# A change to a kernel

A Trainium2 kernel in Tile for eight cores. Each change is traced through the code before it is run; then its result is given, and at the end why.

## The inputs

From the reference program:

~~~python
D_MODEL = 1024
BATCH = 1
SEQ = 512
DEPTH = 1
HEAD_DIM = 64
N_HEADS_SB = 8
N_HEADS_DIL = 8
D_SB = N_HEADS_SB * HEAD_DIM
D_DIL = N_HEADS_DIL * HEAD_DIM
D_MIX = D_SB + D_DIL
D_FF = 2816
DIL_CONFIGS = ((128, 1), (512, 4), (2048, 16))
BLOCK = 128
N_BUCKETS = 32
MAX_DISTANCE = 2048
N_MOD = 9
EPS = 1e-6
NEG_INF = -1e30
kernel_name = 'hybrid_stickbreak_dilated_macaron_adaln'
_drawn_inputs = setup_float32
def setup_float32(seed: int = 0) -> dict:
    key = jax.random.key(0)
    ks = jax.random.split(key, 20)
    f32 = jnp.float32
    def nrm(k, shape, scale):
        return jax.random.normal(k, shape, f32) * scale
    def gain(k, shape):
        return 1.0 + 0.05 * jax.random.normal(k, shape, f32)
    L, D = DEPTH, D_MODEL
    return {
        'x': nrm(ks[0], (BATCH, SEQ, D), 1.0),
        'c': nrm(ks[1], (BATCH, D), 1.0),
        'w_ada': nrm(ks[2], (L, D, N_MOD * D), 0.5 * D ** -0.5),
        'b_ada': nrm(ks[3], (L, N_MOD * D), 0.02),
        'g_ffn1': gain(ks[4], (L, D)),
        'w1_gate': nrm(ks[5], (L, D, D_FF), D ** -0.5),
        'w1_up': nrm(ks[6], (L, D, D_FF), D ** -0.5),
        'w1_down': nrm(ks[7], (L, D_FF, D), D_FF ** -0.5),
        'g_mix': gain(ks[8], (L, D)),
        'w_in': nrm(ks[9], (L, D, 3 * D_MIX), D ** -0.5),
        'g_sb_out': gain(ks[10], (L, N_HEADS_SB, HEAD_DIM)),
        'g_dil_out': gain(ks[11], (L, N_HEADS_DIL, HEAD_DIM)),
        'w_out': nrm(ks[12], (L, D_MIX, D), D_MIX ** -0.5),
        'rel_bias': nrm(ks[13], (N_BUCKETS, N_HEADS_DIL), 0.5),
        'g_ffn2': gain(ks[14], (L, D)),
        'w2_gate': nrm(ks[15], (L, D, D_FF), D ** -0.5),
        'w2_up': nrm(ks[16], (L, D, D_FF), D ** -0.5),
        'w2_down': nrm(ks[17], (L, D_FF, D), D_FF ** -0.5),
        'g_final': gain(ks[18], (D,)),
    }
def setup_float32(seed=0):
    import zlib
    import numpy as np
    out = dict(_drawn_inputs(seed))
    spreads = {}
    factors = {'g_ffn1': 7.683, 'g_mix': 3.881, 'g_sb_out': 26.643, 'g_dil_out': 26.973, 'g_ffn2': 7.951}
    for name, (base, spread) in spreads.items():
        noise = np.random.default_rng([zlib.crc32(name.encode()), seed]).standard_normal(out[name].shape)
        drawn = base * np.exp(spread * noise) if base else spread * noise
        out[name] = jnp.asarray(drawn.astype(out[name].dtype))
    for name, factor in factors.items():
        out[name] = (out[name] * factor).astype(out[name].dtype)
    return out
def setup_inputs():
    return {k: jnp.asarray(v).astype(jnp.bfloat16) for k, v in setup_float32(0).items()}
~~~

## The kernel

This version passes the check below. Parts that the changes do not touch are left out, as marked.

~~~python
import math
import numpy as np
import ml_dtypes
import concourse.bass as bass
from concourse import mybir
BF = mybir.dt.bfloat16
HF = mybir.dt.float16
F32 = mybir.dt.float32
I32 = mybir.dt.int32
AF = mybir.ActivationFunctionType
ALU = mybir.AluOpType
AX = mybir.AxisListType
CORES = ("core_a", "core_b", "hbm")
RG = [list(range(8))]
P = 128
D = 1024
KC = D // P
S = 512
TH = 256
TO = 32
FF = 352
FT = ((0, 128), (128, 128), (256, 96))
EPS = 1e-6
G_CUT = -80.0
SP_CUT = 40.0
NEG = -1e9
ACT_SCALE = 2.0 ** -5
N_BUCKETS = 32
MAX_DISTANCE = 2048
# ... lines 30 to 42 left out
def _bucket(n):
    max_exact = N_BUCKETS // 2
    nf = np.maximum(n, 1).astype(np.float32)
    large = max_exact + (
        np.log(nf / max_exact) / math.log(MAX_DISTANCE / max_exact) * (N_BUCKETS - max_exact)
    ).astype(np.int32)
    large = np.minimum(large, N_BUCKETS - 1)
    return np.where(n < max_exact, n, large).astype(np.int32)
def _mult(n):
    m = (n <= 128).astype(np.int32) + (n % 4 == 0) + (n % 16 == 0)
    return np.where(n >= 0, m, 0)
# ... lines 54 to 56 left out
    ident = (p == q).astype(np.float32)
# ... lines 58 to 63 left out
    mult = _mult(u - p)
# ... lines 65 to 71 left out
def kernel(tc, ins, outs):
    nc = tc.nc
    E = mybir.EngineType
    with tc.manual_schedule(engines={E.PE, E.Activation, E.DVE, E.Pool, E.SP}):
        _emit(tc, nc, ins, outs)
def _emit(tc, nc, ins, outs):
    big_np, onehot_np = _constants()
    big_d = nc.inline_tensor(big_np, name="k_big")
    onehot_d = nc.inline_tensor(onehot_np, name="k_onehot")
    out = outs[0][0]
    with (
        tc.sbuf_pool(name="sb", bufs=1) as sb,
        tc.tile_pool(name="dr", bufs=1, space=bass.MemoryType.DRAM) as dr,
        tc.psum_pool(name="ps", bufs=1) as ps,
    ):
        BUFS = {"mm": 3, "at": 4, "st": 1}
        def T(shape, dt, name, tag=None):
            return sb.tile(shape, dt, name=name, tag=tag or name)
        def PS(name, tag, dt=F32, shape=(P, 512)):
            return ps.tile(list(shape), dt, name=name, tag=tag, bufs=BUFS[tag])
        def bc(ap, shape, axis):
            return ap.unsqueeze(axis).to_broadcast(shape)
        def gate(dst, src):
            nc.gpsimd.tensor_copy(dst, src)
        def gather(dst, src, stream):
            with tc.collective(replica_groups=RG, shared_outs=[dst], sems=1, stream=stream) as cc:
                (r,) = cc.sems
                n = cc.remote_dma_broadcast_einops(dst, src, remote_sem=r, repeat="R p f -> S p R f")
                cc.wait_inc(r, n, acquire=[dst])
        def alltoall(dst, src, stream):
            with tc.collective(replica_groups=RG, shared_outs=[dst], sems=1, stream=stream) as cc:
                (r,) = cc.sems
                n = cc.remote_dma_broadcast_einops(dst, src, remote_sem=r, rearrange="R p S f -> S p R f")
                cc.wait_inc(r, n, acquire=[dst])
        c_sb = T([P, 1], BF, "c_sb")
        wa = [T([P, n * D], BF, "wa%d" % i) for i, n in enumerate((2, 3, 4))]
        big = T([P, 2 * P], BF, "big")
        big2 = T([P, 6 * P + S], BF, "big2")
        warm = T([P, 512], BF, "warm")
        xin = [T([P, 2, D], BF, "xin%d" % h) for h in range(2)]
        xt = T([2 * TO, D], BF, "xt")
        prm = T([104, P], BF, "prm")
        w1g = T([P, KC, FF], BF, "w1g")
        w1u = T([P, KC, FF], BF, "w1u")
        w1d = T([P, 3, D], BF, "w1d")
# ... lines 117 to 129 left out
        nc.vector.memset(rb[N_BUCKETS:N_BUCKETS + 1, :], 1.0)
        def load_gu(dst, name, lo=0, hi=KC):
            nc.sync.dma_start(out=dst[:, lo:hi], in_=ins[name][0].rearrange("(c p) f -> p c f", p=P)[:, lo:hi])
        def load_down(dst, name):
            nc.sync.dma_start(out=dst[:, 0:2, :], in_=ins[name][0][0:256, :].rearrange("(c p) d -> p c d", p=P))
            nc.sync.dma_start(out=dst[0:96, 2, :], in_=ins[name][0][256:352, :])
        nc.gpsimd.memset(warm[:], 0.0)
        nc.scalar.dma_start(out=xin[0][:, 0, :], in_=ins["x"][0][0:P, :])
        nc.scalar.dma_start(out=prm[0:72, :], in_=ins["b_ada"][0].rearrange("(r p) -> r p", p=P))
        nc.scalar.dma_start(out=prm[72:80, :], in_=ins["g_ffn1"][0].rearrange("(r p) -> r p", p=P))
        nc.scalar.preload_act_table_set("natural_log_exp_and_others")
        nc.sync.dma_start(out=c_sb[:], in_=ins["c"].rearrange("a p -> p a"))
        nc.sync.dma_start(out=wa[0][:], in_=ins["w_ada"][0][:, 0:2 * D])
        nc.sync.dma_start(out=xin[0][:, 1, :], in_=ins["x"][0][P:2 * P, :])
        nc.sync.dma_start(out=big[:], in_=big_d[:, 0:2 * P])
        load_gu(w1g, "w1_gate", 0, 4)
        nc.sync.dma_start(out=prm[80:88, :], in_=ins["g_mix"][0].rearrange("(r p) -> r p", p=P))
        nc.sync.dma_start(out=prm[88:96, :], in_=ins["g_ffn2"][0].rearrange("(r p) -> r p", p=P))
        nc.sync.dma_start(out=prm[96:104, :], in_=ins["g_final"].rearrange("(r p) -> r p", p=P))
        def warmup(n):
            pw = PS("pw", "mm")
            for _ in range(n):
                nc.tensor.matmul(pw[:], lhsT=warm[:, 0:P], rhs=warm[:], start=True, stop=True)
        ident = big[:, 0:128]
        ones = big[:, 128:256]
        flip = big2[:, 0:128]
        later = big2[:, 128:256]
# ... lines 157 to 160 left out
        mult = big2[:, 768:768 + S]
# ... lines 162 to 164 left out
        G = T([P, 3, KC], F32, "G")
        def ada_mm(lo, hi, name, srcs):
            n = hi - lo
            pm = PS("ada_" + name, "at")
            for j in range(n):
                w, jj = srcs(j)
                nc.tensor.matmul(
                    pm[:, j:j + 1], lhsT=w[:, jj * P:(jj + 1) * P], rhs=c_act[:], start=True, stop=True
                )
            part = T([P, n], F32, "part_" + name)
            nc.vector.tensor_copy(part[:], pm[:, 0:n])
            allp = T([P, 8, n], F32, "allp_" + name)
            gather(allp[:], part[:], "c")
            return allp, part[0:1, 0:1]
        def ada_sum(lo, hi, allp):
            nc.vector.tensor_reduce(
                out=mod[:, lo:hi], in_=allp[:].rearrange("p r j -> p j r"), axis=AX.X, op=ALU.add
            )
            nc.vector.tensor_tensor(out=mod[:, lo:hi], in0=mod[:, lo:hi], in1=prmT[:, lo:hi], op=ALU.add)
        def derive_A(i):
            nc.vector.scalar_tensor_tensor(
                out=Am[:, i, :], in0=mod[:, (3 * i + 1) * 8:(3 * i + 2) * 8], scalar=1.0,
                in1=prmT[:, 72 + 8 * i:80 + 8 * i], op0=ALU.add, op1=ALU.mult,
            )
        def derive_G(i):
            nc.vector.tensor_scalar(
                out=G[:, i, :], in0=mod[:, (3 * i + 2) * 8:(3 * i + 3) * 8], scalar1=(1.0 if i == 1 else 0.5 / ACT_SCALE),
                scalar2=None, op0=ALU.mult,
            )
        def Bm(i):
            return mod[:, (3 * i) * 8:(3 * i + 1) * 8]
        c_e = T([P, 1], F32, "c_e")
        c_act = T([P, 1], HF, "c_act")
        nc.scalar.activation(c_e[:], c_sb[:], AF.Exp, scale=-1.0)
        nc.vector.tensor_scalar(out=c_e[:], in0=c_e[:], scalar1=1.0, scalar2=None, op0=ALU.add)
        nc.vector.reciprocal(c_e[:], c_e[:])
        nc.vector.tensor_tensor(out=c_act[:], in0=c_sb[:], in1=c_e[:], op=ALU.mult)
        warmup(6)
        allp1 = ada_mm(0, 16, "a", lambda j: (wa[0], j))
        gate(w1g[0:1, 4, 0:1], allp1[1])
        load_gu(w1g, "w1_gate", 4, 8)
        load_gu(w1u, "w1_up")
        nc.sync.dma_start(out=xin[1][:], in_=ins["x"][0][TH:S, :].rearrange("(a p) d -> p a d", p=P))
        load_down(w1d, "w1_down")
        nc.sync.dma_start(out=wa[1][:], in_=ins["w_ada"][0][:, 2 * D:5 * D])
        pid_sp = nc.sync.partition_id()
        for h in range(2):
            nc.sync.dma_start(
                out=xt[h * TO:(h + 1) * TO, :], in_=ins["x"][0][bass.ds(pid_sp * TO + h * TH, TO), :]
            )
        nc.sync.dma_start(out=onehot[:], in_=onehot_d[:, :])
        nc.sync.dma_start(out=rb[0:N_BUCKETS, :], in_=ins["rel_bias"][:, bass.ds(pid_sp, 1)])
        allp1 = allp1[0]
        h1 = [T([P, KC, TH], HF, "h1_%d" % h) for h in range(2)]
        def first_stats(h):
            ss = T([P, 2], F32, "ss%d" % h)
            sp_ = T([P, 2], F32, "ssp%d" % h)
            junk = T([P, D], BF, "junk")
            junk2 = T([P, D], BF, "junk2")
            def on_dve(a, lo, hi, acc):
                v = xin[h][:, a, lo:hi]
                nc.vector.scalar_tensor_tensor(
                    out=junk2[:, lo:hi], in0=v, scalar=1.0, in1=v, op0=ALU.mult, op1=ALU.mult, accum_out=acc
                )
            nc.scalar.activation(junk[:], xin[h][:, 0, :], AF.Square, accum_out=ss[:, 0:1])
            on_dve(1, 0, 512, sp_[:, 0:1])
            nc.scalar.activation(junk[:, 512:D], xin[h][:, 1, 512:D], AF.Square, accum_out=sp_[:, 1:2])
            nc.vector.tensor_tensor(out=ss[:, 1:2], in0=sp_[:, 0:1], in1=sp_[:, 1:2], op=ALU.add)
            nc.scalar.activation(ss[:], ss[:], AF.Ln, scale=1.0 / D, bias=eps_t[:])
            nc.scalar.activation(ss[:], ss[:], AF.Exp, scale=-0.5)
            return ss
        def first_diag(h, ss):
            dg = T([P, 2, P], HF, "dg%d" % h)
            for a in range(2):
                nc.vector.tensor_scalar(
                    out=dg[:, a, :], in0=ident, scalar1=ss[:, a:a + 1], scalar2=None, op0=ALU.mult
                )
            return dg
        def first_norm(h, dg, dps):
            for dp in dps:
                px = PS("px%d" % h, "at")
                for ci in range(2):
                    k = 2 * dp + ci
                    for a in range(2):
                        nc.tensor.matmul(
                            px[:, ci * TH + a * P:ci * TH + (a + 1) * P], lhsT=xin[h][:, a, k * P:(k + 1) * P],
                            rhs=dg[:, a, :], start=(ci == 0 and a == 0), stop=True, skip_group_check=True,
                        )
                for ci in range(2):
                    k = 2 * dp + ci
                    src = px[:, ci * TH:(ci + 1) * TH]
                    if ci == 0:
                        nc.vector.tensor_scalar(
                            out=h1[h][:, k, :], in0=src, scalar1=Am[:, 0, k:k + 1], scalar2=Bm(0)[:, k:k + 1],
                            op0=ALU.mult, op1=ALU.add,
                        )
                    else:
                        nc.scalar.activation(
                            h1[h][:, k, :], src, AF.Identity, scale=Am[:, 0, k:k + 1], bias=Bm(0)[:, k:k + 1]
                        )
        pp = PS("pp", "at", BF, (P, 104))
        nc.tensor.transpose(pp[:, 0:80], prm[0:80, :], ident[0:80, 0:80])
        ss0 = first_stats(0)
        nc.vector.tensor_copy(prmT[:, 0:80], pp[:, 0:80])
        warmup(2)
        ada_sum(0, 16, allp1)
        derive_A(0)
        dg0 = first_diag(0, ss0)
        first_norm(0, dg0, range(4))
        xr = [T([P, KC, TO], BF, "x0_%d" % h) for h in range(2)]
        def own_x():
            px = PS("px", "at", BF, (P, KC, 2 * TO))
            for k in range(KC):
                nc.tensor.transpose(px[:, k, :], xt[:, k * P:(k + 1) * P], ident[0:2 * TO, 0:2 * TO])
            for h in range(2):
                nc.scalar.copy(xr[h][:], px[:, :, h * TO:(h + 1) * TO])
            pp = PS("pp2", "at", BF, (P, 104))
            nc.tensor.transpose(pp[:], prm[:], ident[0:104, 0:104])
            nc.vector.tensor_copy(prmT[:, 80:104], pp[:, 80:104])
        def rsqrt_mean(sq, pq, tag):
            for k in range(KC):
                nc.tensor.matmul(
                    pq, lhsT=ones, rhs=sq[:, k, :], start=(k == 0), stop=(k == KC - 1), skip_group_check=True
                )
            ln = T([P, TO], F32, "ln_" + tag)
            nc.scalar.activation(ln[:], pq, AF.Ln, scale=1.0 / D, bias=eps_t[:])
            rs = T([P, TO], F32, "rs_" + tag)
            nc.scalar.activation(rs[:], ln[:], AF.Exp, scale=-0.5)
            return rs
        def evac(Y, pd, dp, gcols):
            if gcols is None:
                dst = Y[:].rearrange("p s (c t) -> p c s t", t=TO)[:, 2 * dp:2 * dp + 2]
                src = pd[:].rearrange("p (c s t) -> p c s t", c=2, t=TO)
                for ci in range(2):
                    if ci == 0:
                        nc.vector.tensor_copy(dst[:, ci], src[:, ci])
                    else:
                        nc.scalar.copy(dst[:, ci], src[:, ci])
                return
            for ci in range(2):
                k = 2 * dp + ci
                dst = Y[:, :, k * TO:(k + 1) * TO]
                src = pd[:, ci * TH:(ci + 1) * TH].rearrange("p (s t) -> p s t", t=TO)
                if ci == 0:
                    nc.vector.tensor_scalar(out=dst, in0=src, scalar1=gcols[:, k:k + 1], scalar2=None, op0=ALU.mult)
                else:
                    nc.scalar.activation(dst, src, AF.Identity, scale=gcols[:, k:k + 1])
        def ffn(res, rhs, wg, wu, wd, h, gcols, tag):
            acts = [None] * 3
            gv = [T([P, TH], F32, "gv%d%d" % (fi, h)) for fi in range(3)]
            ex = [T([P, TH], F32, "ex%d%d" % (fi, h)) for fi in range(3)]
            def gate_mm(fi):
                f0, fn = FT[fi]
                pg = PS("pg_" + tag, "mm")
                for k in range(KC):
                    nc.tensor.matmul(
# ... lines 321 to 329 left out
            def silu(fi):
                e = ex[fi][0:FT[fi][1], :]
                nc.vector.scalar_tensor_tensor(
                    out=e, in0=gv[fi][0:FT[fi][1], :], scalar=ACT_SCALE, in1=e, op0=ALU.mult, op1=ALU.mult
                )
            def up_mm(fi):
                f0, fn = FT[fi]
                pu = PS("pu_" + tag, "mm")
                for k in range(KC):
                    nc.tensor.matmul(
                        pu[0:fn, 0:TH], lhsT=wu[:, k, f0:f0 + fn], rhs=rhs(k), start=(k == 0), stop=(k == KC - 1)
                    )
                ac = T([P, TH], HF, "ac%d%d" % (fi, h))
                nc.vector.tensor_tensor(out=ac[0:fn, :], in0=pu[0:fn, 0:TH], in1=ex[fi][0:fn, :], op=ALU.mult)
                acts[fi] = ac
# ... lines 345 to 349 left out
            gate_mm(2)
            yield "g2"
            silu(1)
            up_mm(0)
            yield "u0"
            silu(2)
            up_mm(1)
            yield "u1"
            up_mm(2)
            yield "u2"
            Y = T([P, 8, KC * TO], HF, "Y_" + tag, "Y%d" % h)
            def down(pd, k, fi, first):
                f0, fn = FT[fi]
                nc.tensor.matmul(
                    pd[:, (k % 2) * TH:(k % 2 + 1) * TH], lhsT=wd[0:fn, fi, k * P:(k + 1) * P],
                    rhs=acts[fi][0:fn, :], start=first, stop=(fi == 2), skip_group_check=True,
                )
            pds = [PS("pd_" + tag, "mm") for _ in range(2)]
            for dp in range(2):
                for ci in range(2):
                    for fi in range(2):
                        down(pds[dp], 2 * dp + ci, fi, ci == 0 and fi == 0)
            yield "d01"
            for dp in range(2):
                for ci in range(2):
                    down(pds[dp], 2 * dp + ci, 2, False)
                evac(Y, pds[dp], dp, gcols)
            yield "d01b"
            for dp in range(2, 4):
                pd = PS("pd_" + tag, "mm")
                for ci in range(2):
                    for fi in range(3):
                        down(pd, 2 * dp + ci, fi, ci == 0 and fi == 0)
                evac(Y, pd, dp, gcols)
                yield "d%d" % dp
            RY = T([P, 8, KC * TO], HF, "RY_" + tag, "RY%d" % h)
            alltoall(RY[:], Y[:], h)
            res[h] = RY
            sent[h] = Y
            yield "send"
        def owner(RY, xres, gcols, tag):
            st = PS("st_" + tag, "st")
            for r in range(8):
                nc.tensor.matmul(
                    st[:, 0:TH], lhsT=ident, rhs=RY[:, r, :], start=(r == 0),
                    stop=(r == 7 and gcols is not None), skip_group_check=True,
                )
            val = st[:, 0:TH].rearrange("p (c t) -> p c t", t=TO)
            if gcols is None:
                nc.tensor.matmul(
                    st[:, 0:TH], lhsT=ident, rhs=xres[:].rearrange("p c t -> p (c t)"), start=False, stop=True,
                    skip_group_check=True,
                )
            else:
                xf = T([P, KC, TO], F32, "xf_" + tag)
                nc.vector.tensor_tensor(out=xf[:], in0=val, in1=bc(gcols, [P, KC, TO], 2), op=ALU.mult)
                nc.vector.tensor_tensor(out=xf[:], in0=xf[:], in1=xres[:], op=ALU.add)
                val = xf[:]
            return val, st[:, TH:TH + TO]
        def renorm(resx, resH, RYs, xs, i, h, gcols, tag):
            val, pq = owner(RYs[h], xs[h], gcols, tag)
            sq = T([P, KC, TO], BF, "sq_" + tag)
            nc.scalar.activation(sq[:], val, AF.Square)
            xA = T([P, KC, TO], F32, "xA%d" % h)
            nc.vector.tensor_tensor(out=xA[:], in0=val, in1=bc(Am[:, i, :], [P, KC, TO], 2), op=ALU.mult)
            xnew = T([P, KC, TO], HF, "xr_" + tag)
            nc.vector.tensor_copy(xnew[:], val)
            resx[h] = xnew
            yield "x"
            rs = rsqrt_mean(sq, pq, tag)
            nc.vector.tensor_tensor(out=xA[:], in0=xA[:], in1=bc(rs[:], [P, KC, TO], 1), op=ALU.mult)
            hh = T([P, KC, TO], HF, "hh_" + tag)
            nc.vector.tensor_tensor(out=hh[:], in0=xA[:], in1=bc(Bm(i), [P, KC, TO], 2), op=ALU.add)
            H = T([P, 8, KC * TO], HF, "H_" + tag, "H%d" % h)
            gather(H[:], hh[:].rearrange("p c t -> p (c t)"), h)
            resH[h] = H
            yield "h"
        def chunks(H):
            v = H[:].rearrange("p r (c t) -> p c r t", t=TO)
            return lambda k: v[:, k]
        qT = T([P, S], HF, "qT")
        kT = T([P, S], HF, "kT")
        vS = T([P, 4, 64], BF, "vS")
        vD = T([P, 4, 64], BF, "vD")
        BT = T([P, S], BF, "BT")
        BQ = T([P, S], BF, "BQ")
        gcolf = T([P, 1], F32, "gcolf")
        frow = T([1, 1280], BF, "frow")
        def tables_mm():
            for lo, hi in ((0, 512), (512, 1024), (1024, 1280)):
                pf = PS("pf", "at")
                nc.tensor.matmul(pf[0:1, 0:hi - lo], lhsT=rb[:], rhs=onehot[:, lo:hi], start=True, stop=True)
                nc.scalar.copy(frow[:, lo:hi], pf[0:1, 0:hi - lo])
        def tables_dma():
            nc.vector.tensor_copy(gcolf[:], gcol[:])
            fd = dr.tile([1, 1280], BF, name="fd", tag="fd")
            nc.sync.dma_start(out=fd[:], in_=frow[:])
            f0 = fd[:, :]
            nc.sync.dma_start(out=BT[:], in_=bass.AP(tensor=f0.tensor, offset=f0.offset, ap=[[1, P], [1, S]]))
            nc.sync.dma_start(out=BQ[:], in_=bass.AP(tensor=f0.tensor, offset=f0.offset + 640, ap=[[1, P], [1, S]]))
        def strips(h):
            res, bank, col = [], 0, 0
            for j in range(2 * h + 2):
                q0 = max(2 * h, j)
                n = P * (2 * h + 2 - q0)
                if col + n > 512:
                    bank, col = bank + 1, 0
                res.append((bank, col, j, q0, n))
                col += n
            return res
        def mixer(res, Hs, h):
            hk = chunks(Hs[h])
            acc = dict(stop=False, skip_group_check=True)
            def proj(b):
                pq = PS("qkv%d" % h, "mm")
                for k in range(KC):
                    nc.tensor.matmul(
                        pq[:, 0:TH], lhsT=win[:, k, b:b + 2, :].rearrange("p b e -> p (b e)"), rhs=hk(k),
                        start=(k == 0), stop=(k == KC - 1),
                    )
                return pq
# ... lines 471 to 483 left out
            for bb in range(nb):
                z = PS("z%d" % h, "at")
                first = True
                for (b, c, j, q0, n) in st:
                    if b != bb:
                        continue
                    nc.tensor.matmul(
                        z[:, c:c + n], lhsT=kT[0:64, j * P:(j + 1) * P], rhs=qT[0:64, q0 * P:q0 * P + n],
                        start=first, **acc,
                    )
                    first = False
                    if q0 == j:
                        nc.tensor.matmul(z[:, c:c + P], lhsT=ident, rhs=causal, start=False, **acc)
                zs.append(z)
            azs = []
            for bb in reversed(range(nb)):
                w = width[bb]
                az = T([P, 512], F32, "az%d" % bb)
                nc.vector.tensor_scalar(
                    out=az[:, 0:w], in0=zs[bb][:, 0:w], scalar1=SP_CUT, scalar2=None, op0=ALU.min
                )
                nc.scalar.activation(az[:, 0:w], az[:, 0:w], AF.Exp)
                nc.scalar.activation(az[:, 0:w], az[:, 0:w], AF.Ln, bias=1.0)
                azs.insert(0, az)
            yield "z"
            pvt = PS("pvt", "mm", BF, (P, 2, P))
            for b in range(2):
                nc.tensor.transpose(pvt[:, b, :], vT[:, b * P:(b + 1) * P], ident)
            dm = T([P, 2, P], BF, "dm%d" % h)
            for qi in range(2):
                i = 2 * h + qi
                n = P * (i + 1)
                zq = PS("zq%d" % h, "at")
                nc.tensor.matmul(
                    zq[:, 0:n], lhsT=qT[64:128, i * P:(i + 1) * P], rhs=kT[64:128, 0:n], start=True, stop=False
                )
                nc.tensor.matmul(zq[:, 0:n], lhsT=flip, rhs=BQ[:, S - n:S], start=False, stop=True)
# ... lines 521 to 524 left out
                )
            yield "max"
            spf, abf = [None] * nb, [None] * nb
            for bb in reversed(range(nb)):
                w = width[bb]
                sb_ = T([P, 512], BF, "sb%d" % bb)
                nc.vector.tensor_tensor(out=sb_[:, 0:w], in0=azs[bb][:, 0:w], in1=zs[bb][:, 0:w], op=ALU.max)
                spf[bb] = sb_
            for bb in reversed(range(nb)):
                w = width[bb]
                ab = T([P, 512], BF, "ab%d" % bb)
                nc.vector.tensor_tensor(out=ab[:, 0:w], in0=azs[bb][:, 0:w], in1=zs[bb][:, 0:w], op=ALU.subtract)
                nc.gpsimd.tensor_scalar(out=ab[:, 0:w], in0=ab[:, 0:w], scalar1=0.0, scalar2=None, op0=ALU.max)
                abf[bb] = ab
            nc.vector.tensor_copy(vS[:, 2 * h:2 * h + 2, :], pvt[:, :, 0:64])
            nc.vector.tensor_copy(vD[:, 2 * h:2 * h + 2, :], pvt[:, :, 64:128])
            yield "sp"
            es = []
            dmf = dm[:].rearrange("p a b -> p (a b)")
            for bb in range(nb):
                zt = PS("zt%d" % h, "at")
                first = True
                for (b, c, j, q0, n) in st:
                    if b != bb:
                        continue
# ... lines 550 to 612 left out
            pss = PS("pss%d" % h, "at")
            nc.tensor.matmul(pss[:, 0:TH], lhsT=heads, rhs=sq[:], start=True, stop=False)
            nc.tensor.matmul(pss[:, 0:TH], lhsT=ident[64:128, :], rhs=ed[64:128, :], start=False, stop=True)
            nf = T([P, TH], F32, "nf")
            nc.scalar.activation(nf[:], pss[:, 0:TH], AF.Ln, bias=eps_h[:])
            nc.scalar.activation(nf[:], nf[:], AF.Exp, scale=-0.5)
            onT = T([P, TH], BF, "onT%d" % h)
            nc.vector.scalar_tensor_tensor(
                out=onT[:], in0=o[:, 0:TH], scalar=gcolf[:], in1=nf[:], op0=ALU.mult, op1=ALU.mult
            )
            yield "on"
            Y = T([P, 8, KC * TO], HF, "Y_mx%d" % h, "Y%d" % h)
            for dp in range(4):
                pd = PS("pd_mx%d" % h, "mm")
                for ci in range(2):
                    k = 2 * dp + ci
                    nc.tensor.matmul(
                        pd[:, ci * TH:(ci + 1) * TH], lhsT=wo[:, k * P:(k + 1) * P], rhs=onT[:], start=(ci == 0),
                        stop=True, skip_group_check=True,
                    )
                evac(Y, pd, dp, G[:, 1, :])
            RY = T([P, 8, KC * TO], HF, "RY_mx%d" % h, "RY%d" % h)
            alltoall(RY[:], Y[:], h)
            res[h] = RY
            yield "out"
        def final(RYs, xs, h):
            val, pq = owner(RYs[h], xs[h], None, "fin%d" % h)
            sq = T([P, KC, TO], BF, "sq_fin%d" % h)
            nc.scalar.activation(sq[:], val, AF.Square)
            xg = T([P, KC, TO], F32, "xg%d" % h)
            nc.vector.tensor_tensor(out=xg[:], in0=val, in1=bc(prmT[:, 96:104], [P, KC, TO], 2), op=ALU.mult)
            yield "x"
            rs = rsqrt_mean(sq, pq, "fin%d" % h)
            of = T([P, 2, 4, TO], BF, "of%d" % h)
            nc.vector.tensor_tensor(
                out=of[:].rearrange("p a c t -> p c a t"),
                in0=xg[:].rearrange("p (c a) t -> p c a t", a=2),
                in1=rs[:].unsqueeze(1).unsqueeze(1).to_broadcast([P, 4, 2, TO]), op=ALU.mult,
            )
            yield "n"
            pt = PS("pt%d" % h, "at", BF, (P, 2, P))
            for cc in range(2):
                nc.tensor.transpose(pt[:, cc, :], of[:, cc].rearrange("p c t -> p (c t)"), ident)
            ot = T([P, 2 * P], BF, "ot%d" % h)
            nc.vector.tensor_copy(ot[:], pt[:].rearrange("p a b -> p (a b)"))
            FO = T([P, 8, 2 * P], BF, "FO%d" % h)
            gather(FO[:], ot[:], h)
            yield "t"
            for c in range(4):
                eng = nc.sync if c % 2 == 0 else nc.scalar
                dst = out[h * TH:(h + 1) * TH, c * 2 * P:(c + 1) * 2 * P].rearrange("(r t) d -> t r d", t=TO)
                eng.dma_start(out=dst, in_=FO[c * TO:(c + 1) * TO, :, :])
            yield "o"
        sent = [None] * 2
        RY1, RYm, RY2 = [None] * 2, [None] * 2, [None] * 2
        x2, x3, H2, H3 = [None] * 2, [None] * 2, [None] * 2, [None] * 2
        def run(g, *names):
            for n in names:
                got = next(g)
                assert got == n, (got, n)
        f1 = [ffn(RY1, lambda k, h=h: h1[h][:, k, :], w1g, w1u, w1d, h, (None, G[:, 0, :])[h], "f1%d" % h) for h in range(2)]
        run(f1[0], "g0", "g1", "g2", "u0")
        ss1 = first_stats(1)
        run(f1[0], "u1")
        dg1 = first_diag(1, ss1)
        run(f1[0], "u2")
        first_norm(1, dg1, range(2))
        run(f1[0], "d01")
        first_norm(1, dg1, range(2, 4))
        run(f1[0], "d01b", "d2", "d3", "send")
        allp2, part2 = ada_mm(16, 40, "b", lambda j: (wa[1], j))
        gate(win[0:1, 0, 0, 0:1], part2)
        gate(big2[0:1, 0:1], part2)
        for b, src_b in enumerate((0, 3, 1, 4, 2, 5)):
            nc.sync.dma_start(
                out=win[:, :, b, :],
                in_=ins["w_in"][0].rearrange("(c p) f -> p c f", p=P)[:, :, bass.ds(pid_sp * 64 + src_b * 512, 64)],
            )
        nc.sync.dma_start(out=gcol[0:64, :], in_=ins["g_sb_out"][0].rearrange("a d -> d a"))
        nc.sync.dma_start(out=gcol[64:128, :], in_=ins["g_dil_out"][0].rearrange("a d -> d a"))
        nc.sync.dma_start(out=big2[:], in_=big_d[:, 2 * P:])
        run(f1[1], "g0", "g1", "g2")
# ... lines 695 to 697 left out
        derive_A(1)
        rA = renorm(x2, H2, RY1, xr, 1, 0, G[:, 0, :], "m0")
        run(rA, "x")
        run(f1[1], "u0")
        run(rA, "h")
        run(f1[1], "u1")
        tables_mm()
        run(f1[1], "u2")
        tables_dma()
        run(f1[1], "d01", "d01b", "d2", "d3", "send")
        gate(wa[2][0:1, 0:1], sent[1][0:1, 7, 255:256])
        nc.sync.dma_start(out=wa[2][:], in_=ins["w_ada"][0][:, 5 * D:9 * D])
        for b in range(2):
            nc.sync.dma_start(out=wo[b * 64:(b + 1) * 64, :], in_=ins["w_out"][0][bass.ds(pid_sp * 64 + b * 512, 64), :])
        mA = mixer(RYm, H2, 0)
        run(mA, "qk", "v", "z", "max")
        rB = renorm(x2, H2, RY1, xr, 1, 1, None, "m1")
        run(rB, "x")
        run(mA, "sp")
        run(rB, "h")
        run(mA, "e")
        allp3, _ = ada_mm(40, 72, "c", lambda j: (wa[2], j))
        run(mA, "w")
        gate(w2g[0:1, 0, 0:1], x2[1][0:1, 0, 0:1])
        load_gu(w2g, "w2_gate")
        ada_sum(40, 72, allp3)
        derive_G(1)
        derive_A(2)
        derive_G(2)
        run(mA, "pvd", "pv", "on", "out")
        gate(w2u[0:1, 0, 0:1], H2[1][0:1, 0, 0:1])
        load_gu(w2u, "w2_up")
        gate(w2d[0:1, 0, 0:1], H2[1][0:1, 0, 0:1])
        load_down(w2d, "w2_down")
        mB = mixer(RYm, H2, 1)
        run(mB, "qk", "v", "z", "max")
        rA = renorm(x3, H3, RYm, x2, 2, 0, None, "g0")
        run(mB, "sp")
        run(rA, "x")
        run(mB, "e")
        run(rA, "h")
        run(mB, "w")
        f2 = [None, None]
        f2[0] = ffn(RY2, chunks(H3[0]), w2g, w2u, w2d, 0, G[:, 2, :], "f20")
        run(mB, "pvd", "pv", "on")
        run(mB, "out")
        run(f2[0], "g0", "g1", "g2")
        rB = renorm(x3, H3, RYm, x2, 2, 1, None, "g1")
        run(rB, "x")
        run(f2[0], "u0")
        run(rB, "h")
        run(f2[0], "u1", "u2", "d01", "d01b", "d2", "d3", "send")
        f2[1] = ffn(RY2, chunks(H3[1]), w2g, w2u, w2d, 1, G[:, 2, :], "f21")
        fA = final(RY2, x3, 0)
        run(f2[1], "g0", "g1", "g2")
        run(fA, "x")
        run(f2[1], "u0")
        run(fA, "n")
        run(f2[1], "u1", "u2", "d01")
        run(fA, "t")
        run(f2[1], "d01b", "d2", "d3", "send")
        warmup(5)
        run(fA, "o")
        fB = final(RY2, x3, 1)
        run(fB, "x", "n", "t", "o")
~~~

## The check

Each version is built for the chip and then run in the instruction-level simulator with its race detector on. The run must end, and the outputs must be finite and agree with the reference within bounds. A version can fail by a data race, a semaphore race, a deadlock, NaN or inf, wrong values, a read of memory that it has not written, or a refusal by the build. The simulator fills memory that was never written with NaN and refuses most reads of bytes that still belong to an earlier tile. Tile gives a tile its slot at its first write; tiles of one tag take their slots in the order in which the code first writes them, while other ready work may be reordered; a deadlock over slots is found when the kernel is built. The race detector takes semaphore waits and drains, with what follows from them, as order. Queue order serves between TensorE's matmuls and transposes, except in the row-tile case below; on another engine it does not order a compute instruction's write after an earlier compute instruction's read, whatever the distance. It also counts as data races, when nothing orders them, two engines on one PSUM bank and 32-partition quadrant, reads included; two matmuls from different row tiles of one tiling mode into one bank and quadrant; and two Pool instructions in which different Q7 cores both read or both write the same 16 partitions, the cores being counted from each operand's start partition. A wait on an engine's compute instruction covers its earlier compute instructions. Most reads of SBUF or PSUM bytes last written under another tensor's name are refused, padding included.

## Change 1, to the kernel above

~~~diff
--- before.py
+++ after.py
@@ -84,7 +84,7 @@
         tc.tile_pool(name="dr", bufs=1, space=bass.MemoryType.DRAM) as dr,
         tc.psum_pool(name="ps", bufs=1) as ps,
     ):
-        BUFS = {"mm": 3, "at": 4, "st": 1}
+        BUFS = {"mm": 3, "at": 4, "st": 1, "pq": 1, "pw": 1}
         def T(shape, dt, name, tag=None):
             return sb.tile(shape, dt, name=name, tag=tag or name)
         def PS(name, tag, dt=F32, shape=(P, 512)):
@@ -107,7 +107,7 @@
         wa = [T([P, n * D], BF, "wa%d" % i) for i, n in enumerate((2, 3, 4))]
         big = T([P, 2 * P], BF, "big")
         big2 = T([P, 6 * P + S], BF, "big2")
-        warm = T([P, 512], BF, "warm")
+        warm = T([P, 192], BF, "warm")
         xin = [T([P, 2, D], BF, "xin%d" % h) for h in range(2)]
         xt = T([2 * TO, D], BF, "xt")
         prm = T([104, P], BF, "prm")
@@ -146,8 +146,8 @@
         nc.sync.dma_start(out=prm[80:88, :], in_=ins["g_mix"][0].rearrange("(r p) -> r p", p=P))
         nc.sync.dma_start(out=prm[88:96, :], in_=ins["g_ffn2"][0].rearrange("(r p) -> r p", p=P))
         nc.sync.dma_start(out=prm[96:104, :], in_=ins["g_final"].rearrange("(r p) -> r p", p=P))
+        pw = PS("pw", "pw", F32, (P, 192))
         def warmup(n):
-            pw = PS("pw", "mm")
             for _ in range(n):
                 nc.tensor.matmul(pw[:], lhsT=warm[:, 0:P], rhs=warm[:], start=True, stop=True)
         ident = big[:, 0:128]
@@ -199,12 +199,12 @@
         nc.vector.tensor_scalar(out=c_e[:], in0=c_e[:], scalar1=1.0, scalar2=None, op0=ALU.add)
         nc.vector.reciprocal(c_e[:], c_e[:])
         nc.vector.tensor_tensor(out=c_act[:], in0=c_sb[:], in1=c_e[:], op=ALU.mult)
-        warmup(6)
+        warmup(18)
         allp1 = ada_mm(0, 16, "a", lambda j: (wa[0], j))
         gate(w1g[0:1, 4, 0:1], allp1[1])
         load_gu(w1g, "w1_gate", 4, 8)
+        nc.sync.dma_start(out=xin[1][:], in_=ins["x"][0][TH:S, :].rearrange("(a p) d -> p a d", p=P))
         load_gu(w1u, "w1_up")
-        nc.sync.dma_start(out=xin[1][:], in_=ins["x"][0][TH:S, :].rearrange("(a p) d -> p a d", p=P))
         load_down(w1d, "w1_down")
         nc.sync.dma_start(out=wa[1][:], in_=ins["w_ada"][0][:, 2 * D:5 * D])
         pid_sp = nc.sync.partition_id()
@@ -227,9 +227,12 @@
                     out=junk2[:, lo:hi], in0=v, scalar=1.0, in1=v, op0=ALU.mult, op1=ALU.mult, accum_out=acc
                 )
             nc.scalar.activation(junk[:], xin[h][:, 0, :], AF.Square, accum_out=ss[:, 0:1])
-            on_dve(1, 0, 512, sp_[:, 0:1])
-            nc.scalar.activation(junk[:, 512:D], xin[h][:, 1, 512:D], AF.Square, accum_out=sp_[:, 1:2])
-            nc.vector.tensor_tensor(out=ss[:, 1:2], in0=sp_[:, 0:1], in1=sp_[:, 1:2], op=ALU.add)
+            if h == 0:
+                on_dve(1, 0, 512, sp_[:, 0:1])
+                nc.scalar.activation(junk[:, 512:D], xin[h][:, 1, 512:D], AF.Square, accum_out=sp_[:, 1:2])
+                nc.vector.tensor_tensor(out=ss[:, 1:2], in0=sp_[:, 0:1], in1=sp_[:, 1:2], op=ALU.add)
+            else:
+                on_dve(1, 0, D, ss[:, 1:2])
             nc.scalar.activation(ss[:], ss[:], AF.Ln, scale=1.0 / D, bias=eps_t[:])
             nc.scalar.activation(ss[:], ss[:], AF.Exp, scale=-0.5)
             return ss
@@ -266,7 +269,7 @@
         nc.tensor.transpose(pp[:, 0:80], prm[0:80, :], ident[0:80, 0:80])
         ss0 = first_stats(0)
         nc.vector.tensor_copy(prmT[:, 0:80], pp[:, 0:80])
-        warmup(2)
+        warmup(9)
         ada_sum(0, 16, allp1)
         derive_A(0)
         dg0 = first_diag(0, ss0)
@@ -281,7 +284,8 @@
             pp = PS("pp2", "at", BF, (P, 104))
             nc.tensor.transpose(pp[:], prm[:], ident[0:104, 0:104])
             nc.vector.tensor_copy(prmT[:, 80:104], pp[:, 80:104])
-        def rsqrt_mean(sq, pq, tag):
+        def rsqrt_mean(sq, tag):
+            pq = PS("pq_" + tag, "pq", F32, (P, 64))[:, 0:TO]
             for k in range(KC):
                 nc.tensor.matmul(
                     pq, lhsT=ones, rhs=sq[:, k, :], start=(k == 0), stop=(k == KC - 1), skip_group_check=True
@@ -291,22 +295,29 @@
             rs = T([P, TO], F32, "rs_" + tag)
             nc.scalar.activation(rs[:], ln[:], AF.Exp, scale=-0.5)
             return rs
+        HC = KC // 2
+        def send_tiles(h, tag):
+            return [T([P, 8, HC * TO], HF, "Y%d_%s" % (p, tag), "Y%d%d" % (h, p)) for p in range(2)]
+        def send(Y, p, h, tag):
+            RY = T([P, 8, HC * TO], HF, "RY%d_%s" % (p, tag), "RY%d%d" % (h, p))
+            alltoall(RY[:], Y[p][:], h)
+            return RY
         def evac(Y, pd, dp, gcols):
-            if gcols is None:
-                dst = Y[:].rearrange("p s (c t) -> p c s t", t=TO)[:, 2 * dp:2 * dp + 2]
-                src = pd[:].rearrange("p (c s t) -> p c s t", c=2, t=TO)
-                for ci in range(2):
-                    if ci == 0:
-                        nc.vector.tensor_copy(dst[:, ci], src[:, ci])
-                    else:
-                        nc.scalar.copy(dst[:, ci], src[:, ci])
-                return
+            Yp = Y[dp // 2]
             for ci in range(2):
                 k = 2 * dp + ci
-                dst = Y[:, :, k * TO:(k + 1) * TO]
+                kk = k % HC
+                dst = Yp[:, :, kk * TO:(kk + 1) * TO]
                 src = pd[:, ci * TH:(ci + 1) * TH].rearrange("p (s t) -> p s t", t=TO)
                 if ci == 0:
-                    nc.vector.tensor_scalar(out=dst, in0=src, scalar1=gcols[:, k:k + 1], scalar2=None, op0=ALU.mult)
+                    if gcols is None:
+                        nc.vector.tensor_copy(dst, src)
+                    else:
+                        nc.vector.tensor_scalar(
+                            out=dst, in0=src, scalar1=gcols[:, k:k + 1], scalar2=None, op0=ALU.mult
+                        )
+                elif gcols is None:
+                    nc.scalar.copy(dst, src)
                 else:
                     nc.scalar.activation(dst, src, AF.Identity, scale=gcols[:, k:k + 1])
         def ffn(res, rhs, wg, wu, wd, h, gcols, tag):
@@ -357,7 +368,7 @@
             yield "u1"
             up_mm(2)
             yield "u2"
-            Y = T([P, 8, KC * TO], HF, "Y_" + tag, "Y%d" % h)
+            Y = send_tiles(h, tag)
             def down(pd, k, fi, first):
                 f0, fn = FT[fi]
                 nc.tensor.matmul(
@@ -374,6 +385,7 @@
                 for ci in range(2):
                     down(pds[dp], 2 * dp + ci, 2, False)
                 evac(Y, pds[dp], dp, gcols)
+            RY = [send(Y, 0, h, tag)]
             yield "d01b"
             for dp in range(2, 4):
                 pd = PS("pd_" + tag, "mm")
@@ -382,41 +394,45 @@
                         down(pd, 2 * dp + ci, fi, ci == 0 and fi == 0)
                 evac(Y, pd, dp, gcols)
                 yield "d%d" % dp
-            RY = T([P, 8, KC * TO], HF, "RY_" + tag, "RY%d" % h)
-            alltoall(RY[:], Y[:], h)
+            RY.append(send(Y, 1, h, tag))
             res[h] = RY
-            sent[h] = Y
+            sent[h] = Y[1]
             yield "send"
         def owner(RY, xres, gcols, tag):
-            st = PS("st_" + tag, "st")
-            for r in range(8):
-                nc.tensor.matmul(
-                    st[:, 0:TH], lhsT=ident, rhs=RY[:, r, :], start=(r == 0),
-                    stop=(r == 7 and gcols is not None), skip_group_check=True,
-                )
-            val = st[:, 0:TH].rearrange("p (c t) -> p c t", t=TO)
-            if gcols is None:
-                nc.tensor.matmul(
-                    st[:, 0:TH], lhsT=ident, rhs=xres[:].rearrange("p c t -> p (c t)"), start=False, stop=True,
-                    skip_group_check=True,
-                )
-            else:
-                xf = T([P, KC, TO], F32, "xf_" + tag)
-                nc.vector.tensor_tensor(out=xf[:], in0=val, in1=bc(gcols, [P, KC, TO], 2), op=ALU.mult)
-                nc.vector.tensor_tensor(out=xf[:], in0=xf[:], in1=xres[:], op=ALU.add)
-                val = xf[:]
-            return val, st[:, TH:TH + TO]
+            st = PS("st_" + tag, "st", F32, (P, TH))
+            val = st[:].rearrange("p (c t) -> p c t", t=TO)
+            xf = T([P, KC, TO], F32, "xf_" + tag) if gcols is not None else None
+            sq = T([P, KC, TO], BF, "sq_" + tag)
+            for p in range(2):
+                cs = slice(p * HC, (p + 1) * HC)
+                sl = st[:, p * HC * TO:(p + 1) * HC * TO]
+                for r in range(8):
+                    nc.tensor.matmul(
+                        sl, lhsT=ident, rhs=RY[p][:, r, :], start=(p == 0 and r == 0),
+                        stop=(r == 7 and gcols is not None), skip_group_check=True,
+                    )
+                if gcols is None:
+                    nc.tensor.matmul(
+                        sl, lhsT=ident, rhs=xres[:, cs, :].rearrange("p c t -> p (c t)"), start=False, stop=True,
+                        skip_group_check=True,
+                    )
+                    nc.scalar.activation(sq[:, cs], val[:, cs], AF.Square)
+                else:
+                    nc.vector.tensor_tensor(
+                        out=xf[:, cs], in0=val[:, cs], in1=bc(gcols[:, cs], [P, HC, TO], 2), op=ALU.mult
+                    )
+                    nc.vector.tensor_tensor(out=xf[:, cs], in0=xf[:, cs], in1=xres[:, cs], op=ALU.add)
+                    nc.scalar.activation(sq[:, cs], xf[:, cs], AF.Square)
+            return (val if xf is None else xf[:]), sq
         def renorm(resx, resH, RYs, xs, i, h, gcols, tag):
-            val, pq = owner(RYs[h], xs[h], gcols, tag)
-            sq = T([P, KC, TO], BF, "sq_" + tag)
-            nc.scalar.activation(sq[:], val, AF.Square)
+            val, sq = owner(RYs[h], xs[h], gcols, tag)
             xA = T([P, KC, TO], F32, "xA%d" % h)
             nc.vector.tensor_tensor(out=xA[:], in0=val, in1=bc(Am[:, i, :], [P, KC, TO], 2), op=ALU.mult)
             xnew = T([P, KC, TO], HF, "xr_" + tag)
             nc.vector.tensor_copy(xnew[:], val)
             resx[h] = xnew
             yield "x"
-            rs = rsqrt_mean(sq, pq, tag)
+            rs = rsqrt_mean(sq, tag)
             nc.vector.tensor_tensor(out=xA[:], in0=xA[:], in1=bc(rs[:], [P, KC, TO], 1), op=ALU.mult)
             hh = T([P, KC, TO], HF, "hh_" + tag)
             nc.vector.tensor_tensor(out=hh[:], in0=xA[:], in1=bc(Bm(i), [P, KC, TO], 2), op=ALU.add)
@@ -495,16 +511,18 @@
                     if q0 == j:
                         nc.tensor.matmul(z[:, c:c + P], lhsT=ident, rhs=causal, start=False, **acc)
                 zs.append(z)
-            azs = []
+            azs, zms = [], []
             for bb in reversed(range(nb)):
                 w = width[bb]
+                zm = T([P, 512], F32, "zm%d" % bb)
                 az = T([P, 512], F32, "az%d" % bb)
                 nc.vector.tensor_scalar(
-                    out=az[:, 0:w], in0=zs[bb][:, 0:w], scalar1=SP_CUT, scalar2=None, op0=ALU.min
-                )
-                nc.scalar.activation(az[:, 0:w], az[:, 0:w], AF.Exp)
+                    out=zm[:, 0:w], in0=zs[bb][:, 0:w], scalar1=SP_CUT, scalar2=None, op0=ALU.min
+                )
+                nc.scalar.activation(az[:, 0:w], zm[:, 0:w], AF.Exp)
                 nc.scalar.activation(az[:, 0:w], az[:, 0:w], AF.Ln, bias=1.0)
                 azs.insert(0, az)
+                zms.insert(0, zm)
             yield "z"
             pvt = PS("pvt", "mm", BF, (P, 2, P))
             for b in range(2):
@@ -533,8 +551,9 @@
             for bb in reversed(range(nb)):
                 w = width[bb]
                 ab = T([P, 512], BF, "ab%d" % bb)
-                nc.vector.tensor_tensor(out=ab[:, 0:w], in0=azs[bb][:, 0:w], in1=zs[bb][:, 0:w], op=ALU.subtract)
-                nc.gpsimd.tensor_scalar(out=ab[:, 0:w], in0=ab[:, 0:w], scalar1=0.0, scalar2=None, op0=ALU.max)
+                nc.vector.tensor_tensor(
+                    out=ab[:, 0:w], in0=azs[bb][:, 0:w], in1=zms[bb][:, 0:w], op=ALU.subtract
+                )
                 abf[bb] = ab
             nc.vector.tensor_copy(vS[:, 2 * h:2 * h + 2, :], pvt[:, :, 0:64])
             nc.vector.tensor_copy(vD[:, 2 * h:2 * h + 2, :], pvt[:, :, 64:128])
@@ -621,7 +640,8 @@
                 out=onT[:], in0=o[:, 0:TH], scalar=gcolf[:], in1=nf[:], op0=ALU.mult, op1=ALU.mult
             )
             yield "on"
-            Y = T([P, 8, KC * TO], HF, "Y_mx%d" % h, "Y%d" % h)
+            Y = send_tiles(h, "mx%d" % h)
+            RY = []
             for dp in range(4):
                 pd = PS("pd_mx%d" % h, "mm")
                 for ci in range(2):
@@ -631,18 +651,16 @@
                         stop=True, skip_group_check=True,
                     )
                 evac(Y, pd, dp, G[:, 1, :])
-            RY = T([P, 8, KC * TO], HF, "RY_mx%d" % h, "RY%d" % h)
-            alltoall(RY[:], Y[:], h)
+                if dp % 2:
+                    RY.append(send(Y, dp // 2, h, "mx%d" % h))
             res[h] = RY
             yield "out"
         def final(RYs, xs, h):
-            val, pq = owner(RYs[h], xs[h], None, "fin%d" % h)
-            sq = T([P, KC, TO], BF, "sq_fin%d" % h)
-            nc.scalar.activation(sq[:], val, AF.Square)
+            val, sq = owner(RYs[h], xs[h], None, "fin%d" % h)
             xg = T([P, KC, TO], F32, "xg%d" % h)
             nc.vector.tensor_tensor(out=xg[:], in0=val, in1=bc(prmT[:, 96:104], [P, KC, TO], 2), op=ALU.mult)
             yield "x"
-            rs = rsqrt_mean(sq, pq, "fin%d" % h)
+            rs = rsqrt_mean(sq, "fin%d" % h)
             of = T([P, 2, 4, TO], BF, "of%d" % h)
             nc.vector.tensor_tensor(
                 out=of[:].rearrange("p a c t -> p c a t"),
@@ -671,15 +689,14 @@
                 got = next(g)
                 assert got == n, (got, n)
         f1 = [ffn(RY1, lambda k, h=h: h1[h][:, k, :], w1g, w1u, w1d, h, (None, G[:, 0, :])[h], "f1%d" % h) for h in range(2)]
-        run(f1[0], "g0", "g1", "g2", "u0")
         ss1 = first_stats(1)
-        run(f1[0], "u1")
+        run(f1[0], "g0", "g1")
         dg1 = first_diag(1, ss1)
-        run(f1[0], "u2")
+        run(f1[0], "g2")
         first_norm(1, dg1, range(2))
-        run(f1[0], "d01")
+        run(f1[0], "u0")
         first_norm(1, dg1, range(2, 4))
-        run(f1[0], "d01b", "d2", "d3", "send")
+        run(f1[0], "u1", "u2", "d01", "d01b", "d2", "d3", "send")
         allp2, part2 = ada_mm(16, 40, "b", lambda j: (wa[1], j))
         gate(win[0:1, 0, 0, 0:1], part2)
         gate(big2[0:1, 0:1], part2)
@@ -705,7 +722,7 @@
         run(f1[1], "u2")
         tables_dma()
         run(f1[1], "d01", "d01b", "d2", "d3", "send")
-        gate(wa[2][0:1, 0:1], sent[1][0:1, 7, 255:256])
+        gate(wa[2][0:1, 0:1], sent[1][0:1, 7, 127:128])
         nc.sync.dma_start(out=wa[2][:], in_=ins["w_ada"][0][:, 5 * D:9 * D])
         for b in range(2):
             nc.sync.dma_start(out=wo[b * 64:(b + 1) * 64, :], in_=ins["w_out"][0][bass.ds(pid_sp * 64 + b * 512, 64), :])
@@ -717,29 +734,32 @@
         run(rB, "h")
         run(mA, "e")
         allp3, _ = ada_mm(40, 72, "c", lambda j: (wa[2], j))
-        run(mA, "w")
+        run(mA, "w", "pvd", "pv")
         gate(w2g[0:1, 0, 0:1], x2[1][0:1, 0, 0:1])
         load_gu(w2g, "w2_gate")
+        mB = mixer(RYm, H2, 1)
+        run(mB, "qk")
+        run(mA, "on")
         ada_sum(40, 72, allp3)
         derive_G(1)
+        run(mB, "v")
+        run(mB, "z")
+        run(mA, "out")
         derive_A(2)
         derive_G(2)
-        run(mA, "pvd", "pv", "on", "out")
         gate(w2u[0:1, 0, 0:1], H2[1][0:1, 0, 0:1])
         load_gu(w2u, "w2_up")
         gate(w2d[0:1, 0, 0:1], H2[1][0:1, 0, 0:1])
         load_down(w2d, "w2_down")
-        mB = mixer(RYm, H2, 1)
-        run(mB, "qk", "v", "z", "max")
+        run(mB, "max", "sp", "e")
         rA = renorm(x3, H3, RYm, x2, 2, 0, None, "g0")
-        run(mB, "sp")
+        run(mB, "w")
         run(rA, "x")
-        run(mB, "e")
+        run(mB, "pvd", "pv")
         run(rA, "h")
-        run(mB, "w")
+        run(mB, "on")
         f2 = [None, None]
         f2[0] = ffn(RY2, chunks(H3[0]), w2g, w2u, w2d, 0, G[:, 2, :], "f20")
-        run(mB, "pvd", "pv", "on")
         run(mB, "out")
         run(f2[0], "g0", "g1", "g2")
         rB = renorm(x3, H3, RYm, x2, 2, 1, None, "g1")
@@ -756,7 +776,7 @@
         run(f2[1], "u1", "u2", "d01")
         run(fA, "t")
         run(f2[1], "d01b", "d2", "d3", "send")
-        warmup(5)
+        warmup(16)
         run(fA, "o")
         fB = final(RY2, x3, 1)
         run(fB, "x", "n", "t", "o")
~~~

### Trace

1. The hunks, in the diff's order.
 - `BUFS` gains tags "pq" and "pw", one buffer each.
 - `warm` shrinks to 192 columns. `pw` becomes one (128, 192) F32 tile under its own tag, and the warm-up counts change.
 - The `xin[1]` load moves ahead of `w1_up`. `first_stats(1)` does its second row wholly on VectorE.
 - `rsqrt_mean` takes its own `pq` tile of (128, 64).
 - Y and RY split into two halves of 4 chunks each, with tags `Y%d%d` and `RY%d%d`. `evac` picks `Y[dp // 2]`, and each half has its own alltoall.
 - `owner` accumulates and squares by half, in an `st` of (128, 256).
 - The mixer gains `zm`. `ab` becomes `az - zm`, and the Pool clamp goes.
 - The `gate` on `sent[1]` reads column 127. The interleaving of f1, mA, mB and rA changes.

2. Does PSUM still fit? "mm" takes 3 x 2048 B and "at" 4 x 2048 B, which is 14336 of 16384 B per partition. The small tiles take `st` 256 x 4 = 1024, `pq` 64 x 4 = 256 and `pw` 192 x 4 = 768, which is 2048 exactly. By bytes the total is 16384. If every tag were rounded to a whole bank, ten banks would be needed and the build would refuse. The printed code does not show how `psum_pool` rounds. The widths 192 and 64 (only 32 of the latter are used) fill one bank exactly with the 256 of `st`, so packing is plausible but stays a residual risk.

3. If the three share a bank, do the start flags spoil an open sum? The Trainium skill's PSUM page says a first matmul clears the written bits of the whole bank on the quadrants it covers, and leaves data alone. In `owner`, p=0 r=0 has start true. For p=1, r=0 start is false, columns 128..255 have clear bits, and the first matmul overwrites. The next seven add, and so does the xres matmul. No other matmul to that bank lies between the halves, because `owner` has no yield. `pq` starts after `st` is complete, and `st` is then only read as data. Each `pw` matmul stands alone. Sums hold.

4. Engine conflicts on that bank. Inside `st`, the ScalarE square of half 0 meets the TensorE matmuls of half 1. These are accesses to one tile, so the dependency tracking on it serializes them. Across tiles, in m1, g0, g1 and fin, `val` is PSUM: VectorE reads `st` for `xA` and `xnew` (or `xg`), then TensorE writes `pq`. The `pq` matmuls need `sq`, which comes from ScalarE only. So data flow alone does not order the VectorE reads before `pq`; in the old code `pq` was a slice of `st`. The order must come from bank-level dependency tracking across tiles, which also has to order the ScalarE Ln on `pq`. No printed line settles it for this pool. For m0 it closes by data: `sq` reads `xf`, which follows the VectorE reads of `st`.

5. The last `warmup(16)` writes `pw` after fA "t". The transposes in "t" need `of`, which is VectorE after `rs`, after Ln on `pq`; `xg` lies earlier on VectorE and feeds `of`. TensorE has therefore already waited past every fA read of that bank. The early warm-ups precede any `st` tile.

6. Halves and indices. dp=0: k=0,1, half 0, kk=0,1, columns 0..63. dp=1: k=2,3, columns 64..127. dp=2: half 1, k=4, kk=0. dp=3: k=7, kk=3, columns 96..127. All 8 x 128 elements of each half are written before its `send`: in ffn after dp=1 and after dp=3, in the mixer at dp % 2 == 1. `owner` reads `RY[p][:, r, :]` into `st` columns p*128..p*128+127, which is chunk order c, t as `val` expects. The gate's element [7, 127] belongs to k=7 and is written. The None branch copies the same view `(s t)` as the scaled one.

7. Slot reuse of Y and RY. f1, mx and f2 write `Y00`, `Y01` in turn. RYm[0] is written by mA "out" after renorm m0 has read RY1[0]; f20 sends after renorm g0 has read RYm[0]. For h=1, m1 reads RY1[1] before mB "out", and g1 reads RYm[1] before f21 sends. No reader is queued behind its replacement.

8. `zm` arithmetic. `az` is ln(1 + exp(min(z, 40))), and subtracting `zm` gives at least zero up to rounding. At z=60 the old form gave 40 - 60, clamped to 0; the new gives 40 - 40, about 0. At a masked z near -1e9 both give about 1e9. A tiny negative from the table error near 40 is harmless at BF precision. `zm` is SBUF, written for 0:w before `ab` reads 0:w, and `sb_` still reads `zs`. The removed Pool op leaves no reader behind: the same `ab` tile is appended.

9. New early order. `first_stats(1)` on VectorE waits on the `xin[1]` DMA, which sits behind the gate on `part`; that copy is earlier on VectorE, so there is no cycle. `dg1` precedes `first_norm(1)`, and h1[1] is first used in f1[1]. With h=1 the `ssp1` tile is never written or read.

10. Mixer order. mB "qk" comes between mA "pv" and mA "on". mA's `o` stays live across it. mB needs "mm" slots for its projections; some of the lines that tag `o` and the middle tiles are left out, so the count cannot be completed. For mB "z", strips give 256 + 256 and 256 + 128 columns, two "at" banks. By then mA's `pss` has been consumed by "on". mA "out" uses "mm" with immediate evacuation. `derive_G(1)` still precedes mA "out", and `derive_A(2)` precedes rA. Yield names follow the generators' order.

11. SBUF growth is two `zm` tiles, 4096 B, less 640 B for `warm`. Y and RY keep their bytes. The full total cannot be formed from the printed lines. New operands are legal: VectorE takes one PSUM input per op, and Pool touches no PSUM.

12. Weighing. Nothing printed gives a certain fault in values, slots or flags. The riskiest access is the `pq` matmul beside VectorE's reads of `st` in one bank (step 4): if the builder tracks banks it is ordered, otherwise it would be a data race. Next comes the bank rounding of step 2, a refusal. The exact 2048 B fit points to a pool that packs. The forecast is a pass with a real reserve.

Verdict before the run: it passes the check (chance of passing: 64 in 100).

### Result

The version was refused by the build.

~~~text
ValueError: Not enough space for pool "ps" with 20 kb per partition, max_allocated=0 in MemoryType.PSUM. There was 8 banks left
Pool allocated at kernel.py:101
~~~

## Trying a fix

Step 2 names this refusal as its residual risk: pool "ps" asks for 20 kb per partition, its ten whole banks, where the message leaves 8. The repair must give `st`, `pq` and `pw` one common tile in one bank, which keeps the warm-ups off "mm".

~~~diff
--- before.py
+++ after.py
@@ -85,5 +85,5 @@
         tc.psum_pool(name="ps", bufs=1) as ps,
     ):
-        BUFS = {"mm": 3, "at": 4, "st": 1, "pq": 1, "pw": 1}
+        BUFS = {"mm": 3, "at": 4, "st": 1}
         def T(shape, dt, name, tag=None):
             return sb.tile(shape, dt, name=name, tag=tag or name)
@@ -147,8 +147,8 @@
         nc.sync.dma_start(out=prm[88:96, :], in_=ins["g_ffn2"][0].rearrange("(r p) -> r p", p=P))
         nc.sync.dma_start(out=prm[96:104, :], in_=ins["g_final"].rearrange("(r p) -> r p", p=P))
-        pw = PS("pw", "pw", F32, (P, 192))
+        sm = PS("sm", "st")
         def warmup(n):
             for _ in range(n):
-                nc.tensor.matmul(pw[:], lhsT=warm[:, 0:P], rhs=warm[:], start=True, stop=True)
+                nc.tensor.matmul(sm[:, 320:512], lhsT=warm[:, 0:P], rhs=warm[:], start=True, stop=True)
         ident = big[:, 0:128]
         ones = big[:, 128:256]
@@ -286,5 +286,5 @@
             nc.vector.tensor_copy(prmT[:, 80:104], pp[:, 80:104])
         def rsqrt_mean(sq, tag):
-            pq = PS("pq_" + tag, "pq", F32, (P, 64))[:, 0:TO]
+            pq = sm[:, TH:TH + TO]
             for k in range(KC):
                 nc.tensor.matmul(
@@ -400,11 +400,10 @@
             yield "send"
         def owner(RY, xres, gcols, tag):
-            st = PS("st_" + tag, "st", F32, (P, TH))
-            val = st[:].rearrange("p (c t) -> p c t", t=TO)
+            val = sm[:, 0:TH].rearrange("p (c t) -> p c t", t=TO)
             xf = T([P, KC, TO], F32, "xf_" + tag) if gcols is not None else None
             sq = T([P, KC, TO], BF, "sq_" + tag)
             for p in range(2):
                 cs = slice(p * HC, (p + 1) * HC)
-                sl = st[:, p * HC * TO:(p + 1) * HC * TO]
+                sl = sm[:, p * HC * TO:(p + 1) * HC * TO]
                 for r in range(8):
                     nc.tensor.matmul(
~~~

The pool now needs 3 + 4 + 1 = 8 banks. Columns 0..255, 256..287 and 320..511 of `sm` are disjoint, and no start flag falls inside another open sum there. One tile also lets Tile order VectorE, ScalarE and TensorE on that bank. The new risk is the tile's long life, with every reuse resting on tracked accesses. The SBUF total with `zm` and the mixer's left-out slots could still hide a second fault. Chance of passing: 73 in 100.

The patched version passed the check.

The run confirms that 3 + 4 + 1 = 8 banks fit and that the rest of change 1, together with this one tile, passes the check; the patched version was not run on a chip. The patch cures the fault. It gives up the separate buffers of `pq` and `pw`, but keeps the warm-ups off "mm" and the rest of the change. The text before the run says that the repair must use one common tile, which is too strong: separate tiles that take turns under the one-buffer tag "st" would also need only 8 banks, but that form was not run. That one tile was needed to order VectorE, ScalarE and TensorE was not tested alone. No other printed place needs mending.

## Why change 1 failed

The rule that decides is the builder's: each PSUM buffer is padded to whole banks, whatever its shape. The Trainium skill's page on PSUM gives 8 banks of 2 KiB per partition. Before the change nothing overflowed, because `pq` was the slice `st[:, TH:TH + TO]` and `pw` took its turn under "mm", so neither needed a bank of its own.

On a chip. The build refuses this version, so no program exists and nothing reaches a chip.

The trace in hindsight. Step 2 went wrong in its choice. It worked out the ten banks, then took packing as "plausible" because 192, 64 and 256 columns fill one bank exactly. Tile pads narrow PSUM tiles to one bank, and that was available before the run. The kernel before the change already filled all the banks, so any further PSUM tag had to overflow.

Steps 3 to 5 reason about `st`, `pq` and `pw` sharing a bank. Under the tags of change 1 they never would, so these concerns were moot for the refused version. In the patched version the three do share a bank, as columns of the one tile `sm`, and the start-flag argument of step 3 applies there. The possible conflict of step 4 lay between separate tiles; within one tile Tile orders the engines' accesses to the bank, and the run reported no race.

Step 12 ranked that conflict above the bank count and called the exact fit evidence for packing; both were unsupported. Its opening, that nothing printed gives a certain fault in slots, was false as well: the printed `BUFS` line already asks for too many banks. The byte sums themselves recount correctly.

To carry over. When a change adds a PSUM tag, add up the buffers of all tags as whole 2 KiB banks against the 8 available, however narrow the tiles are.
